# A change to a kernel

A Trainium2 kernel in Tile. Each change is traced through the code before it is run; then its result is given, and at the end why.

## The inputs

From the reference program:

~~~python
D_MODEL = 1024
BATCH = 1
SEQ = 256
DEPTH = 1
GRID_W = 64
CTX_LEN = 256
HEAD_DIM = 64
A_HEADS = 8
A_KV_HEADS = 2
A_GROUP = A_HEADS // A_KV_HEADS
WINDOW = 128
BLOCK = 128
A_SCALE = HEAD_DIM ** -0.5
MLA_HEADS = 8
MLA_NOPE = 64
MLA_ROPE = 32
MLA_V = 64
MLA_Q_LORA = 384
MLA_KV_LORA = 256
MLA_SCALE = (MLA_NOPE + MLA_ROPE) ** -0.5
A_Q_W = A_HEADS * HEAD_DIM
A_KV_W = A_KV_HEADS * HEAD_DIM
PROJ_SPLITS = (A_Q_W, A_Q_W + A_KV_W, A_Q_W + 2 * A_KV_W, A_Q_W + 2 * A_KV_W + MLA_Q_LORA,
               A_Q_W + 2 * A_KV_W + MLA_Q_LORA + MLA_KV_LORA)
PROJ_WIDTH = A_Q_W + 2 * A_KV_W + MLA_Q_LORA + MLA_KV_LORA + MLA_ROPE
MIX_WIDTH = A_HEADS * HEAD_DIM + MLA_HEADS * MLA_V
N_EXPERTS = 32
TOP_K = 4
D_FF = 1024
SWIGLU_LIMIT = 7.0
SWIGLU_ALPHA = 1.702
MOE_BLOCK = 256
ROPE_BASE = 10000.0
EPS = 1e-6
NEG_INF = -1e30
kernel_name = 'hybrid_swa_mla_moe_dit_layer'
_drawn_inputs = setup_inputs
def setup_inputs(seed: int = 0) -> dict:
    key = jax.random.key(seed)
    ks = jax.random.split(key, 24)
    f32 = jnp.float32
    L, D = DEPTH, D_MODEL
    def nrm(k, shape, scale):
        return jax.random.normal(k, shape, f32) * scale
    return {
        'x': nrm(ks[0], (BATCH, SEQ, D), 1.0),
        'c': nrm(ks[1], (BATCH, D), 1.0),
        'ctx': nrm(ks[2], (BATCH, CTX_LEN, D), 1.0),
        'c_ctx': nrm(ks[3], (D,), 1.0),
        'w_ada': nrm(ks[4], (L, D, 6 * D), 0.5 * D ** -0.5),
        'b_ada': nrm(ks[5], (L, 6 * D), 0.02),
        'g_mix_pre': 1.0 + nrm(ks[6], (L, D), 0.1),
        'g_mix_post': 1.0 + nrm(ks[7], (L, D), 0.1),
        'w_in': nrm(ks[8], (L, D, PROJ_WIDTH), D ** -0.5),
        'sink': nrm(ks[9], (L, A_HEADS), 1.0),
        'g_q_a': 1.0 + nrm(ks[10], (L, MLA_Q_LORA), 0.1),
        'w_uq': nrm(ks[11], (L, MLA_Q_LORA, MLA_HEADS * (MLA_NOPE + MLA_ROPE)), MLA_Q_LORA ** -0.5),
        'g_kv_a': 1.0 + nrm(ks[12], (L, MLA_KV_LORA), 0.1),
        'w_ukv': nrm(ks[13], (L, MLA_KV_LORA, MLA_HEADS * (MLA_NOPE + MLA_V)), MLA_KV_LORA ** -0.5),
        'w_o': nrm(ks[14], (L, MIX_WIDTH, D), MIX_WIDTH ** -0.5),
        'g_ffn_pre': 1.0 + nrm(ks[15], (L, D), 0.1),
        'g_ffn_post': 1.0 + nrm(ks[16], (L, D), 0.1),
        'w_router': nrm(ks[17], (L, D, N_EXPERTS), D ** -0.5),
        'b_router': nrm(ks[18], (L, N_EXPERTS), 0.01),
        'w_gate_up': nrm(ks[19], (L, N_EXPERTS, D, 2 * D_FF), D ** -0.5),
        'b_gate_up': nrm(ks[20], (L, N_EXPERTS, 2 * D_FF), 0.02),
        'w_down': nrm(ks[21], (L, N_EXPERTS, D_FF, D), D_FF ** -0.5),
        'b_down': nrm(ks[22], (L, N_EXPERTS, D), 0.02),
    }
def setup_inputs(seed=0):
    import zlib
    import numpy as np
    out = dict(_drawn_inputs(seed))
    spreads = {}
    factors = {'sink': 8.0, 'b_gate_up': 8.0, 'b_down': 8.0, 'g_q_a': 3.477, 'b_router': 4.927}
    for name, (base, spread) in spreads.items():
        noise = np.random.default_rng([zlib.crc32(name.encode()), seed]).standard_normal(out[name].shape)
        drawn = base * np.exp(spread * noise) if base else spread * noise
        out[name] = jnp.asarray(drawn.astype(out[name].dtype))
    for name, factor in factors.items():
        out[name] = (out[name] * factor).astype(out[name].dtype)
    return out
~~~

## The kernel

This version passes the check below. Parts that the changes do not touch are left out, as marked.

~~~python
from contextlib import ExitStack
import concourse.bass as bass
import concourse.tile as tile
from concourse import mybir
from concourse._compat import with_exitstack
F32 = mybir.dt.float32
F32R = mybir.dt.float32r
BF16 = mybir.dt.bfloat16
I32 = mybir.dt.int32
U32 = mybir.dt.uint32
AF = mybir.ActivationFunctionType
ALU = mybir.AluOpType
AX = mybir.AxisListType
PSUM = bass.MemoryType.PSUM
SP = mybir.EngineType.SP
P = 128
D = 1024
KD = D // P
T = 256
NT = T // P
E = 32
TOPK = 4
FF = 1024
CAP = 64
SLOTS = 12
# ... lines 26 to 32 stand in the diff
ALPHA = 1.702
A_SCALE = 64 ** -0.5
B_SCALE = 96 ** -0.5
NEG = -1e30
HEADS_A = [0, 4, 1, 5, 2, 6, 3, 7]
C_ID = 0
C_FOLD = C_ID + P
C_M0 = C_FOLD + CAP
# ... lines 41 to 46 left out
C_EV = C_THR + 1
C_ONE = C_EV + 1
C_END = C_ONE + P
R_CA, R_SA, R_CB, R_SB = 0, 64, 128, 160
R_SINK = 192
R_BR = 200
R_END = 232
G_ADA, G_MPRE, G_QA, G_KVA, G_FPRE, G_SINK = 0, 48, 56, 59, 61, 69
# ... lines 55 to 61 left out
def layer_kernel(ctx, tc, x, cx, cc, wadr, bada, grows, win0, winB, winC, winD, wuqa, wuqb, wukv, wo, wr, wexp, bgu, bgx, bdn, cols, rows, consts, out):
    nc = tc.nc
    V, S, G, PE = nc.vector, nc.scalar, nc.gpsimd, nc.tensor
    cst = ctx.enter_context(tc.tile_pool(name="cst", bufs=1))
    ring = ctx.enter_context(tc.tile_pool(name="ring", bufs=R1))
# ... lines 67 to 69 left out
        return ring.tile([P, 2048], F32, name="slot", tag="slot")
    def wide():
        return ring.tile([P, 2048], F32, name="slot", tag="wide", bufs=2)
# ... lines 73 to 78 left out
    con = cst.tile([P, C_END], F32, name="con")
# ... lines 80 to 87 left out
    nc.sync.dma_start(con, consts)
    ident = con[:, C_ID:C_ID + P]
    fold = con[:, C_FOLD:C_FOLD + CAP]
    iota = con[:, C_IOTA:C_IOTA + P]
    mh = cst.tile([P, 8], F32, name="mh")
    G.memset(mh, -0.5)
    ident_b = cst.tile([P, P], BF16, name="ident_b")
    V.tensor_copy(ident_b, ident)
    tri_b = cst.tile([P, P], BF16, name="tri_b")
    V.tensor_copy(tri_b, con[:, C_TRI:C_TRI + P])
    ones_b = cst.tile([P, P], BF16, name="ones_b")
    V.memset(ones_b, 1.0)
    def rsqrt_mean(ss, n, r2=None):
        r = sm.tile([P, 1], F32, name="rstd", bufs=4)
        V.tensor_scalar(r, ss, 1.0 / n, EPS, op0=ALU.mult, op1=ALU.add)
        if r2 is None:
            r2 = sm.tile([P, 1], F32, name="rstd2", bufs=4)
        G.tensor_tensor(r2, r, mh[:, 0:1], op=ALU.pow)
        return r2
    flip = [0]
    def evac(o, i):
# ... lines 109 to 111 left out
        else:
            S.copy(o, i)
    def split(hi, lo, src, late=False, eng=V):
        a = S.copy(hi, src)
        b = eng.tensor_tensor(lo, src, hi.bitcast(F32), op=ALU.subtract)
# ... lines 117 to 119 left out
    def mm3(o, lhs, rhs, start, stop):
        lh, ll = lhs
        rh, rl = rhs
        PE.matmul(o, lh, rh, start=start, stop=False, skip_group_check=True)
        PE.matmul(o, lh, rl, start=False, stop=False, skip_group_check=True)
        PE.matmul(o, ll, rh, start=False, stop=stop, skip_group_check=True)
# ... lines 126 to 129 left out
    pqa = stA.enter_context(tc.tile_pool(name="pqa", bufs=1))
    stB = ExitStack()
    pq = stB.enter_context(tc.tile_pool(name="pq", bufs=1))
# ... lines 133 to 136 left out
    stQ = ExitStack()
    psb = stQ.enter_context(tc.tile_pool(name="psb", bufs=1, space=PSUM))
    def pmm(shape=(P, 512)):
        return ps.tile(list(shape), F32, name="mm", tag="mm", bufs=4)
    def ptp(shape=(P, 4, P)):
# ... lines 142 to 149 stand in the diff
    wrs = pqa.tile([P, KD, E], F32, name="wrs")
    accs = [pqa.tile([P, D], F32, name=f"accw{i}") for i in range(3)] + [vpost]
    ct = [pqa.tile([P, D], F32, name="ct", tag="ct", bufs=2) for t in range(NT)]
    cqT = pq.tile([P, NT, 3, P], F32, name="cqT", tag="cqT")
    vg = pq.tile([P, 4, 2, 64], F32, name="vg")
    krt = pq.tile([P, 4, 32], F32, name="krt")
    ex = sm.tile([P, KD, 2], F32, name="ex", bufs=1)
    S.activation(ex, ccs, AF.Exp, scale=-1.0)
    V.tensor_scalar(ex, ex, 1.0, None, op0=ALU.add)
    V.reciprocal(ex, ex)
    silu = cst.tile([P, KD, 2], F32, name="silu")
    V.tensor_tensor(silu, ccs, ex, op=ALU.mult)
# ... lines 162 to 165 left out
    S.copy(silu4[:, :, 0:2], silu)
# ... lines 167 to 169 left out
    p1 = st1.enter_context(tc.tile_pool(name="p1", bufs=1, side="right"))
# ... lines 171 to 175 left out
    for q, n in (("a", 3), ("b", 2)):
        p1.tile([P, 2, 1152], F32R, name="ws" + q, tag="ws" + q, bufs=n)
    xraw = [a_.rearrange("p (k j c) -> p k j c", k=4, j=2) for a_ in accs]
    hTl = [p1.tile([P, KD, 2, P], F32R, name=f"hTl{w}") for w in range(2)]
    scr = held(1).rearrange("p (j d) -> p j d", j=2)
    def norm_r(w, j, late=False):
        src = toks[w][j][0]
        ss = sm.tile([P, 1], F32, name="ss", bufs=4)
        a = S.activation(scr[:, j], src, AF.Square, accum_out=ss)
# ... lines 185 to 187 left out
    def norm_t(w, j, r):
        src = toks[w][j][0]
        xn = src if w == 0 else scr[:, j]
        V.tensor_scalar(xn, src, r, None, op0=ALU.mult)
        for g in range(2):
# ... lines 193 to 195 left out
            S.copy(xraw[2 * w + g][:, :, j], p_)
    def fetch(src, n, get=any_slot):
        w = get()
        nc.sync.dma_start(w[:, 0:n], src)
        return w
    def units(tags):
        def load(src, n, use, late=False, eng=V, w=None):
            if w is None:
                w = fetch(src, n)
            m = n // len(use)
            r = []
            for i, q in enumerate(use):
                ei = eng[i] if isinstance(eng, tuple) else eng
                pool, bufs = tags[q]
                pr = pool.tile([P, 2, 1152], F32R, name="ws" + q, tag="ws" + q, bufs=bufs)
                pr = [pr[:, 0, 0:m], pr[:, 1, 0:m]]
                split(pr[0], pr[1], w[:, i * m:(i + 1) * m], late, ei)
                r.append(pr)
            return r
        return load
    def kview(us, c):
        r = []
        for u in us:
            n = u[0].shape[1] // c
            v = [x_[:, 0:n * c].rearrange("p (k c) -> p k c", c=c) for x_ in u]
            r += [[x_[:, k] for x_ in v] for k in range(n)]
        return r
    load1 = units({"a": (p1, 3), "b": (p1, 2)})
    pad = [[pmm((4, 512)) for n in range(2)] for ch in range(2)]
# ... lines 225 to 228 left out
    def ada_mm(ch, s, last):
        if 4 * ch + s in ADA_N:
            w = load_ada(ch * 4 + s)
            for k in range(2):
                for n in range(2):
                    PE.matmul(pad[ch][n], siluz[:, 2 * s + k], w[:, k, n * 512:(n + 1) * 512],
                              start=(s == 0 and k == 0), stop=(last and k == 1), skip_group_check=True)
            return
        us = load1(wadr[ch * 4 + s], 2048, "ab")
        for k in range(2):
            for q in range(2):
                for n in range(2):
                    PE.matmul(pad[ch][n], silu4[:, 2 * s + k], us[k][q][:, n * 512:(n + 1) * 512],
                              start=(s == 0 and k == 0 and q == 0), stop=(last and k == 1 and q == 1),
                              skip_group_check=True)
    for s in range(4):
        for ch in range(2):
            ada_mm(ch, s, s == 3)
# ... lines 247 to 253 stand in the diff
    nc.sync.dma_start(wrs, wr)
    ar_ = held(2).rearrange("p (j d) -> p j d", j=2)
    arow = [ar_[:, j] for j in range(2)]
    pmt = prow((P, 2, KD, 4))
    for ch in range(2):
        for n in range(2):
            evac(arow[ch][0:4, n * 512:(n + 1) * 512], pad[ch][n])
        for k in range(KD):
            PE.transpose(pmt[:, ch, k], arow[ch][0:4, k * P:(k + 1) * P], ident[0:4, 0:4])
    V.tensor_tensor(mod, pmt[:, :, :, 0:2], col[:, G_ADA:G_ADA + 16].rearrange("p (a k) -> p a k", a=2)[:, :, :, None]
                    .to_broadcast([P, 2, KD, 2]), op=ALU.add)
    V.tensor_tensor(mod, mod, pmt[:, :, :, 2:4], op=ALU.add)
    asc = cst.tile([P, KD, 2], F32, name="asc")
    V.scalar_tensor_tensor(asc, mod[:, 1], 1.0, col[:, G_MPRE:G_MPRE + 8][:, :, None].to_broadcast([P, KD, 2]),
                           op0=ALU.add, op1=ALU.mult)
    hTs = []
    def mod_x(w):
        which = toks[w][0][1]
        hi = cst.tile([P, KD, 2, P], F32R, name=f"hTh{w}", tag=f"big{w}")
        for k in range(KD):
            xf = xraw[2 * w + k // 4][:, k % 4]
            sc, bi = asc[:, k, which:which + 1], mod[:, 0, k, which:which + 1]
            V.tensor_scalar(xf, xf, sc, bi, op0=ALU.mult, op1=ALU.add)
            S.copy(hi[:, k], xf)
# ... lines 278 to 288 stand in the diff
    ckvT = [x_.rearrange("p (i k c) -> p i k c", k=2, c=P) for x_ in halves(1024, 0)]
    kv_ = held(1).bitcast(F32R)
    kTg = [kv_[:, 0:512], kv_[:, 512:1024]]
    qTg = [x_.rearrange("p (t j c) -> p t j c", t=NT, c=P) for x_ in halves(1024, 2)]
    def proj(w, ws, n):
        p_ = [pmm((P, n)) for j in range(2)]
        for k in range(KD):
            for j in range(2):
                mm3(p_[j], (hTs[w][0][:, k, j], hTs[w][1][:, k, j]), ws[k], k == 0, k == KD - 1)
        return p_
    def rope(pool, o, i, cos, sin, h, nh):
        a = pool.tile([P, nh, 2, h], F32, name=f"ra{h}{nh}", tag=f"ra{h}", bufs=1)
        b = pool.tile([P, nh, 2, h], F32, name=f"rb{h}{nh}", tag=f"rb{h}", bufs=1)
        cb = cos.rearrange("p (a h) -> p a h", h=h)[:, None].to_broadcast([P, nh, 2, h])
        V.tensor_tensor(a, i, cb, op=ALU.mult)
        for j in range(2):
            sb = sin.rearrange("p (a h) -> p a h", h=h)[:, j][:, None].to_broadcast([P, nh, h])
            V.tensor_tensor(b[:, :, j], i[:, :, 1 - j], sb, op=ALU.mult)
        o = a if o is None else o
        V.tensor_tensor(o, a, b, op=ALU.add)
        return o
    def lowrank(p_, n, dst, sl, gcol):
        ss = sm.tile([P, 1], F32, name="ss", bufs=4)
        cn = pc.tile([P, 384], F32, name="cn")
        S.activation(cn[:, 0:n], p_, AF.Square, accum_out=ss)
        r = rsqrt_mean(ss, n)
        V.tensor_scalar(cn[:, 0:n], p_, r, None, op0=ALU.mult)
        m = n // P
        pt = ptp((P, m, P))
        for k in range(m):
            PE.transpose(pt[:, k], cn[:, k * P:(k + 1) * P], ident)
        for k in range(m):
            g = col[:, gcol + k:gcol + k + 1]
            if dst is cqT:
                S.activation(dst[:, sl, k], pt[:, k], AF.Copy, scale=g)
                continue
            S.activation(dst[0][:, sl, k], pt[:, k], AF.Copy, scale=g)
            V.scalar_tensor_tensor(dst[1][:, sl, k], pt[:, k], g, dst[0].bitcast(F32)[:, sl, k], op0=ALU.mult,
                                   op1=ALU.subtract)
    def stage_b(i, p_):
        t = i - 2
        pv = p_[:, 128:256].rearrange("p (h d) -> p h d", h=2)
        S.copy(vg[:, i], pv)
        kag = pc.tile([P, 2, 2, 32], F32, name="kag")
        kin = p_[:, 0:128].rearrange("p (h a d) -> p h a d", h=2, a=2)
        if t >= 0:
            rope(pc, kag, kin, row[:, t, R_CA:R_CA + 64], row[:, t, R_SA:R_SA + 64], 32, 2)
            rope(sm, krt[:, i].rearrange("p (h a d) -> p h a d", h=1, a=2),
                 p_[:, 256:288].rearrange("p (h a d) -> p h a d", h=1, a=2), row[:, t, R_CB:R_CB + 32],
                 row[:, t, R_SB:R_SB + 32], 16, 1)
        else:
            V.tensor_copy(kag, kin)
            V.tensor_copy(krt[:, i], p_[:, 256:288])
        pt = ptp((P, P))
        PE.transpose(pt, kag.rearrange("p h a d -> p (h a d)"), ident)
        split(kTg[0][:, i * P:(i + 1) * P], kTg[1][:, i * P:(i + 1) * P], pt)
    def stage_a(t, p_):
        qg = rope(pc, None, p_.rearrange("p (h a d) -> p h a d", h=8, a=2), row[:, t, R_CA:R_CA + 64],
                  row[:, t, R_SA:R_SA + 64], 32, 8)
        qf = qg.rearrange("p h a d -> p (h a d)")
        pt = ptp()
        for j in range(4):
            PE.transpose(pt[:, j], qf[:, j * P:(j + 1) * P], ident)
        split(qTg[0][:, t], qTg[1][:, t], pt)
    ones_f = con[:, C_ONE:C_ONE + P]
    ada_n = [0]
    ada_q = []
    def ada_load(pool=None):
        ch, s = divmod(ada_n[0], 4)
        ada_n[0] += 1
        if s == 0:
            G.memset(accs[ch], 0.0)
            nc.sync.dma_start(accs[ch][0:1], bada[ch:ch + 1])
        w = slot() if pool is None else pool.tile([P, 2048], F32, name="ax", tag="ax", bufs=1)
        w = w.rearrange("p (k c) -> p k c", c=D)
        nc.sync.dma_start(w, wadr[8 + ch * 4 + s].rearrange("p (k c) -> p k c", c=D))
        ada_q.append((ch, s, w))
    def ada_do(n=1):
        for _ in range(n):
            ch, s, w = ada_q.pop(0)
            a = accs[ch]
            for k in range(2):
                sk = silu[:, 2 * s + k, 0:1]
                if (ch, s, k) in ADA_G:
                    S.activation(w[:, k], w[:, k], AF.Copy, scale=sk)
                    G.tensor_tensor(a, a, w[:, k], op=ALU.add)
                else:
                    V.scalar_tensor_tensor(a, w[:, k], sk, a, op0=ALU.mult, op1=ALU.add)
    def ada_rest(n, pool=None):
# ... lines 378 to 416 stand in the diff
    p2 = ctx.enter_context(tc.tile_pool(name="p2", bufs=1, side="right", reuse_waits="tile"))
    kTm = [[cst.tile([P, 4, 4 * P], F32R, name=f"kTm{i}", tag=f"big{i}") for i in range(2)],
           [p2.tile([P, 4, 4 * P], F32R, name=f"kTl{i}", tag=f"k{i}") for i in range(2)]]
    qTm = [p2.tile([P, 2, NT, 4, P], F32R, name=f"qTm{i}", tag=f"q{i}") for i in range(2)]
    av = st2.enter_context(tc.tile_pool(name="av", bufs=1, side="right", reuse_waits="tile"))
    vm = av.tile([P, 4, 8, 64], F32, name="vm")
    nsink = sm.tile([P, 8], F32, name="nsink", bufs=1)
    V.tensor_scalar(nsink, row[:, 0, R_SINK:R_SINK + 8], -1.0 / A_SCALE, None, op0=ALU.mult)
    sel = av.tile([P, 4, P], F32R, name="sel")
# ... lines 426 to 436 stand in the diff
        for c in range(2):
            V.tensor_copy(mask_s[64 * h:64 * h + 64, :, c],
                          mask_b[64 * c:64 * c + 64].rearrange("p (t k) -> p t k", t=NT))
    k96 = {}
    def k_mid(i):
        k96[i] = pqa.tile([P, 8, 96], F32, name="k96", tag="ct", bufs=2)
        S.copy(k96[i][:, :, 0:64], pk[i].rearrange("p (h d) -> p h d", h=8))
        S.copy(k96[i][:, :, 64:96], krt[:, i][:, None].to_broadcast([P, 8, 32]))
    def k_flip(i):
        for g in range(2):
            pt = ptp((96, 4, P))
            for j in range(4):
                PE.transpose(pt[:, j], k96[i][:, g * 4 + j], ident)
            ks = slice(i * P, (i + 1) * P)
            split(kTm[0][g][0:96, :, ks], kTm[1][g][0:96, :, ks], pt)
    wq = [fuq[0][:, 0:768], fuq[0][:, 768:1536], fuq[1][:, 0:768]]
    q96 = {}
    def q_up(n, t):
        q96[n, t] = pqa.tile([P, 4, 96], F32, name="q96", tag="ct", bufs=2)
        pq_ = prow((P, 4, 96))
        for k in range(3):
            PE.matmul(pq_, cqT[:, t, k], wq[k][:, n * 384:(n + 1) * 384], start=(k == 0), stop=(k == 2))
        rope(sm, q96[n, t][:, :, 64:96].rearrange("p h (a d) -> p h a d", a=2),
             pq_[:, :, 64:96].rearrange("p h (a d) -> p h a d", a=2), row[:, t, R_CB:R_CB + 32],
             row[:, t, R_SB:R_SB + 32], 16, 4)
        S.copy(q96[n, t][:, :, 0:64], pq_[:, :, 0:64])
    def q_flip(n, t):
        pt = ptp((96, 4, P))
        for j in range(4):
            PE.transpose(pt[:, j], q96[n, t][:, j], ident)
        split(qTm[n][0:96, 0, t], qTm[n][0:96, 1, t], pt)
    wv = []
    def v_split():
        r = slot().bitcast(F32R)
        split(r[:, 0:1024], r[:, 1024:2048], fuq[1][:, 768:1792], eng=G)
        wv.extend([[r[:, k * 512:(k + 1) * 512], r[:, 1024 + k * 512:1536 + k * 512]] for k in range(2)])
    def v_up(i):
        pv = up(i, prow(), wv).rearrange("p (h d) -> p h d", h=8)
        S.copy(vm[:, i], pv)
# ... lines 476 to 481 left out
    oT = {}
    def load_wo(i):
        w = wide()
        nc.sync.dma_start(w, wo[i])
        for k in range(2):
            wov[2 * i + k] = w[:, k * 1024:(k + 1) * 1024]
# ... lines 488 to 493 stand in the diff
        gs_[ch] = pqa.tile([P, D], F32, name="gs", tag="ct", bufs=2)
        S.dma_start(gs_[ch], bass.AP(tensor=grows.tensor, offset=grows.offset + (0 if ch == 0 else 1) * D,
                                             ap=[[0, P], [1, D]]))
    def spread1(ch):
        a, gs = accs[ch], gs_[ch]
        for n in range(2):
            sl = slice(n * 512, (n + 1) * 512)
# ... lines 501 to 508 stand in the diff
        o = vcol[:, ch - 1]
# ... lines 510 to 535 stand in the diff
            s_ = pmm((P, 512))
            PE.matmul(s_, qTm[n][0:96, 0, t, j], kTm[0][n][0:96, j], start=True, stop=True)
            V.tensor_reduce(mxs[n][:, t, j:j + 1], s_, axis=AX.X, op=ALU.max)
    def shift(g):
        m = mxs[g]
        if g == "a":
            m4 = m.rearrange("p t (h c) -> p t h c", h=2)[:, :, :, 0:4]
            V.scalar_tensor_tensor(m4, m4, -1.0, nsink.rearrange("p (h j) -> p h j", h=2)[:, None].to_broadcast([P, NT, 2, 4]),
                                   op0=ALU.mult, op1=ALU.min)
        else:
            V.tensor_scalar(m[:, :, 0:4], m[:, :, 0:4], -1.0, None, op0=ALU.mult)
        p_ = pmm((P, T))
        for t in range(NT):
            PE.transpose(p_[:, t * P:(t + 1) * P], m[:, t], ident)
        r = rows_[g] = av.tile([P, T], F32R, name="nmax", tag="nmax", bufs=2)
        S.copy(r, p_)
        if g == "a":
            for h in range(2):
                ess[h] = av.tile([P, T], F32, name=f"es{h}")
                S.activation(ess[h], r.bitcast(F32), AF.Exp, scale=A_SCALE, bias=col[:, G_SINK + h:G_SINK + h + 1])
    pT_ = {}
    pa_ = {}
    def weights(u):
        a = u < 4
        pT_[u] = [av.tile([P, 4, T], F32, name="pT", bufs=4) for h in range(2)]
        for g in range(2):
            st = [pmm((P, 2, T)) for h in range(2)]
            for kk in range(2):
                kt = 2 * g + kk
                ks = slice(kt * P, (kt + 1) * P)
                ops = []
                for h in range(2):
                    if a:
                        k_ = [x_[HALF[h], ks] for x_ in kTg]
                        q_ = [x_[HALF[h], :, u] for x_ in qTg]
                        sl, r = sel[HALF[h], u], rows_["a"][HALF[h]]
                    else:
                        n, j = divmod(2 * (u - 4) + h, 4)
                        k_ = [x_[n][0:96, j, ks] for x_ in kTm]
                        q_ = [qTm[n][0:96, i, :, j] for i in range(2)]
                        sl, r = sel[0:96, j], rows_[n][0:96]
                    ops.append([(k_[0], q_[0]), (k_[0], q_[1]), (k_[1], q_[0]), (sl, r)])
                for i in range(4):
                    for h in range(2):
                        PE.matmul(st[h][:, kk], *ops[h][i], start=(kk == 0 and i == 0), stop=(i == 3 and not (a and g)),
                                  skip_group_check=True)
                if a and g:
                    t = 3 - kt
                    for c in range(2):
                        for h in range(2):
                            PE.matmul(st[h][:, kk, t * P + c * 64:t * P + c * 64 + 64], mask_s[HALF[h], t, c],
# ... lines 587 to 600 stand in the diff
            for h in range(2):
                vs = vg[:, kt, h] if u < 4 else vm[:, kt, 2 * (u - 4) + h]
                PE.matmul(po[HALF[h], 0], vs, pT[h][:, kt], start=(kt == 0), stop=(kt == 3), skip_group_check=True)
        for h in range(2):
            PE.matmul(po[HALF[h], 1], ones_f[:, 0:64], pa[h][:, 0], start=False, stop=(u >= 4), skip_group_check=True)
        if u < 4:
            for h in range(2):
# ... lines 608 to 616 stand in the diff
                PE.matmul(y[t][n], oT[k][:, t * P:(t + 1) * P], wov[k][:, n * 512:(n + 1) * 512],
                          start=(k == 0), stop=(k == KD - 1), skip_group_check=True)
    rings2 = []
    slots = {}
    tag = {"b0": "big0", "b1": "big1", "d0": "held0", "d1": "held1", "d2": "held2"}
    def load(e, js):
        for j in js:
            q = RSEQ[len(slots) % len(RSEQ)]
            if q in "rw":
                w = slot() if q == "r" else wide()
            elif q == "x":
                w = rings2[0].tile([P, 2048], F32, name="slot2", tag="slot2")
            else:
                w = (cst if q in tag else p2).tile([P, 2048], F32, name="slot2", tag=tag.get(q, q))
            slots[e, j] = w
            nc.sync.dma_start(w, wexp[e * SLOTS + j])
    def ada(n):
        for _ in range(n):
            if ada_n[0] < 16:
                ada_load()
            if ada_q:
                ada_do()
    stM.close()
    stM.enter_context(tc.manual_schedule(engines={SP, *[getattr(mybir.EngineType, e_) for e_ in MANX]}))
    ada_load()
    ada_load()
# ... lines 643 to 731 stand in the diff
    ring2 = ctx.enter_context(tc.tile_pool(name="ring2", bufs=R2, side="right", reuse_waits="tile"))
    rings2.append(ring2)
    load(1, range(1, 4))
    load(0, range(8, 12))
    stN = ExitStack()
    nx = stN.enter_context(tc.tile_pool(name="nx", bufs=2, reuse_waits="tile"))
    masks = []
    hs = [slice(n * 512, (n + 1) * 512) for n in range(2)]
    yv = [pqa.tile([P, D], F32, name="yv", tag="ct", bufs=2) for t in range(NT)]
# ... lines 741 to 744 left out
    def sums(src, n, o=None):
        s1 = sm.tile([P, 1], F32, name="ss", bufs=4)
        V.tensor_tensor(s1, src[:, 0:1], src[:, 1:2], op=ALU.add)
# ... lines 748 to 752 left out
    def ysq(t, n):
        S.activation(sq, y[t][n], AF.Square, accum_out=ssy[t][:, n:n + 1])
    def ymul(t, n):
        V.tensor_tensor(yv[t][:, hs[n]], y[t][n], vmix[:, hs[n]], op=ALU.mult)
    def xa(t, n):
        V.scalar_tensor_tensor(xt[t][:, hs[n]], yv[t][:, hs[n]], rs[t], xt[t][:, hs[n]], op0=ALU.mult, op1=ALU.add)
        S.activation(sq, xt[t][:, hs[n]], AF.Square, accum_out=ssx[t][:, n:n + 1])
    def xb(t, n):
        p_ = pmm((P, 4, P))
        for k in range(4):
            PE.transpose(p_[:, k], xt[t][:, (n * 4 + k) * P:(n * 4 + k + 1) * P], ident)
        S.copy(hT[t][n], p_)
    def logit(t, n):
        if n == 0:
            pls[t] = pmm((P, E))
# ... lines 768 to 770 left out
    def top(t):
        lg = sm.tile([P, E], F32, name="lg")
        V.scalar_tensor_tensor(lg, pls[t], r2[t], rb, op0=ALU.mult, op1=ALU.add)
# ... lines 774 to 780 left out
        V.tensor_tensor(eq, con[:, C_E32:C_E32 + E][:, None].to_broadcast([P, TOPK, E]),
                        f8[:, :, None].to_broadcast([P, TOPK, E]), op=ALU.is_equal)
        mk = sm.tile([P, E], BF16, name="mk")
        V.tensor_reduce(mk, eq.rearrange("p j e -> p e j"), axis=AX.X, op=ALU.max)
        masks.append(mk)
        tk[t] = v8, eq
    def place(t):
        pp = pmm((P, E))
        for u_ in range(t):
            PE.matmul(pp, ones_b, masks[u_], start=(u_ == 0), stop=False)
        PE.matmul(pp, tri_b, masks[t], start=(t == 0), stop=True)
        tk["p", t] = pp
    def pos(t):
        pp = tk["p", t]
        V.scalar_tensor_tensor(posm[t], pp, 1.0, masks[t], op0=ALU.add, op1=ALU.mult)
        V.tensor_scalar(posm[t], posm[t], -1.0, None, op0=ALU.add)
    def weigh(t):
        v8, eq = tk[t]
        nv = sm.tile([P, 1], F32, name="nv")
        V.tensor_scalar(nv, v8[:, 0:1], -1.0, None, op0=ALU.mult)
        w4 = sm.tile([P, TOPK], F32, name="w4")
        sw = sm.tile([P, 1], F32, name="sw")
        S.activation(w4, v8[:, 0:TOPK], AF.Exp, bias=nv, accum_out=sw)
        V.reciprocal(sw, sw)
        V.tensor_scalar(w4, w4, sw, None, op0=ALU.mult)
        V.tensor_tensor(eq, eq, w4[:, :, None].to_broadcast([P, TOPK, E]), op=ALU.mult)
        V.tensor_reduce(wtok[t], eq.rearrange("p j e -> p e j"), axis=AX.X, op=ALU.add)
        ri = sm.tile([P, 1], F32, name="ri")
        V.reciprocal(ri, r2[t])
        V.tensor_scalar(wtr[t], wtok[t], ri, None, op0=ALU.mult)
# ... lines 811 to 814 left out
    oh0 = [sm.tile([P, 2, CAP], F32, name=f"oh{t}", bufs=1) for t in range(NT)]
    def hot(t):
        for i in range(2):
            V.tensor_scalar(oh0[t][:, i], iota[:, 0:CAP], posm[t][:, i:i + 1], r2[t], op0=ALU.is_equal, op1=ALU.mult)
    def warm(n):
        p_ = pmm((P, 2 * P))
        for i in range(n):
            PE.matmul(p_, ident_b, mask_b, start=True, stop=True)
# ... lines 823 to 832 left out
    S.dma_start(bg, bgu)
    def px_tile():
        return pm.tile([P, 4, P], F32, name="px", tag="px", bufs=1)
    class Gather:
        def __init__(self, cols_, eng, oh=None):
            self.cols, self.eng, self.ne = cols_, eng, len(cols_)
            if oh is None:
                oh = [mo.tile([P, 2, CAP], F32, name="oh", tag=f"oh{t}") for t in range(NT)]
                for i, (pos_ap, w_ap) in enumerate(cols_):
                    for t in range(NT):
                        eng.tensor_scalar(oh[t][:, i], iota[:, 0:CAP], pos_ap(t), r2[t], op0=ALU.is_equal, op1=ALU.mult)
            self.oh = oh
            self.x = mo.tile([P, KD, 2, CAP], F32, name="xg", tag="xg")
            self.ctt = []
        def pick(self, px, g):
            ne = self.ne
            for k in range(4):
                kk = g * 4 + k
                for t in range(NT):
                    PE.matmul(px[:, k, 0:ne * CAP], xt[t][:, kk * P:(kk + 1) * P],
                              self.oh[t][:, 0:ne].rearrange("p e c -> p (e c)"),
                              start=(k == 0 and t == 0), stop=(t == NT - 1), skip_group_check=True)
        def keep(self, px, g, spread=False):
            ne = self.ne
# ... lines 857 to 863 stand in the diff
        def take(self, g):
            px = px_tile()
            self.pick(px, g)
            self.keep(px, g)
        def place(self, i):
            ctt = mo.tile([P, NT, P], F32, name="ctt", tag=f"ctt{i}")
            px = px_tile()
            for t in range(NT):
                wo_ = mo.tile([P, 2, CAP], F32, name="wo_", tag=f"wo{t}", bufs=1)
                self.eng.tensor_scalar(wo_, self.oh[t][:, i][:, None].to_broadcast([P, 2, CAP]),
                                       self.cols[i][1](t), None, op0=ALU.mult)
                PE.transpose(px[:, t], wo_.rearrange("p a c -> p (a c)"), ident)
            S.copy(ctt, px[:, 0:NT])
            self.ctt.append(ctt)
    def gemm(pt, wk, lhs, ks, after=None):
        for k in ks:
            for h in range(2):
                PE.matmul(pt[HALF[h]], lhs(k), wk(k, h), start=(k == 0), stop=(k == KD - 1), skip_group_check=True)
    def pw_tile():
        return pm.tile([P, 512], F32, name="pw", tag="pw", bufs=2)
    def evict(pt, name):
        y = mo.tile([P, 512], F32, name=name, tag="gy", bufs=GYB)
        S.copy(y, pt)
        return y
    def flip_z(gu):
        pf = pm.tile([P, 4, 2, CAP], F32, name="pf", tag="pf", bufs=1)
# ... lines 890 to 892 left out
    def swiglu(pf, bias, actT, c):
        z = mo.tile([P, 4, 2, CAP], F32, name="z")
        V.tensor_tensor(z, pf, bias[:, :, :, None].to_broadcast([P, 4, 2, CAP]), op=ALU.add)
        zg, zl = z[:, :, 0], z[:, :, 1]
        V.tensor_scalar(zg, zg, LIMIT, None, op0=ALU.min)
        sg = mo.tile([P, 4, CAP], F32, name="sg")
        S.activation(sg, zg, AF.Sigmoid, scale=ALPHA)
        V.tensor_scalar(zl, zl, LIMIT, -LIMIT, op0=ALU.min, op1=ALU.max)
        V.tensor_tensor(sg, zg, sg, op=ALU.mult)
        V.scalar_tensor_tensor(actT[:, 4 * c:4 * c + 4], zl, 1.0, sg, op0=ALU.add, op1=ALU.mult)
    def scatter(y, ctt, last=False):
        for t in range(NT):
            for n in range(2):
                PE.matmul(acc[t][n], ctt[HALF[n], t], y[HALF[n]], start=False, stop=last, skip_group_check=True)
    def act_tile():
        return mo.tile([P, KD, CAP], F32, name="actT")
# ... lines 909 to 911 left out
    def pre(p, eng=G, oh=None):
        es = (2 * p, 2 * p + 1)
        g = Gather([(lambda t, e=e: posm[t][:, e:e + 1], lambda t, e=e: wtr[t][:, e:e + 1]) for e in es], eng, oh)
        for i, e in enumerate(es):
# ... lines 916 to 920 left out
    def first(t):
# ... lines 922 to 925 left out
        for n in range(2):
            PE.matmul(acc[t][n], wT, bd[:, n * 512:(n + 1) * 512], start=True, stop=False, skip_group_check=True)
    bd = mo.tile([E, D], F32, name="bd", tag="xg")
    S.dma_start(bd, bdn)
    g0 = pre(0, V, oh0)
# ... lines 931 to 937 stand in the diff
    flag = cst.tile([P, 1], F32, name="flag")
    cnt = cst.tile([1, 1], I32, name="cnt")
    def count():
        mk3 = []
        for t in range(NT):
# ... lines 943 to 946 left out
        for t in range(NT):
            PE.matmul(px[0:NL, 0:1], mk3[t].rearrange("p a e -> p (a e)"), ones_b[:, 0:1], start=(t == 0),
                      stop=(t == NT - 1), skip_group_check=True)
        V.tensor_tensor(flag[0:NL], px[0:NL, 0:1], con[0:NL, C_THR:C_THR + 1], op=ALU.is_gt)
        PE.matmul(px[0:1, 1:2], flag[0:NL], con[0:NL, C_ONE:C_ONE + 1], start=True, stop=True,
                  skip_group_check=True)
# ... lines 953 to 977 left out
    def loads(n):
        for q in order[:n]:
            if q not in slots:
                load(q[0], (q[1],))
    G_(0, 0, LOW)
    G_(0, 0, HIGH)
    for e in range(E):
        loads(12 * e + 12)
        nxt = e + 1 < E
        if e == 0:
# ... lines 988 to 996 left out
            for i in range(2):
                g0.place(i)
# ... lines 999 to 1022 left out
    def finish():
        ssy = [sm.tile([P, 2], F32, name="ssy") for t in range(NT)]
        f = [slot() for t in range(NT)]
        for t in range(NT):
            for n in range(2):
                S.activation(f[t][:, D + n * 512:D + n * 512 + 512], acc[t][n], AF.Square, accum_out=ssy[t][:, n:n + 1])
# ... lines 1029 to 1042 left out
        before = ov[:, NL:NL + 1]
# ... lines 1044 to 1095 left out
def _layout(i):
# ... lines 1097 to 1110 left out
    kb = np.concatenate([win[:, :, 512:768], win[:, :, 1408:1440]], 2).reshape(2, 4, P, 288)
# ... lines 1112 to 1149 left out
    con = np.zeros((P, C_END), f)
# ... lines 1151 to 1181 left out
~~~

## The check

Each version is built for the chip and then run in the instruction-level simulator with its race detector on. The run must end, and the outputs must be finite and agree with the reference within bounds. A version can fail by a data race, a semaphore race, a deadlock, NaN or inf, wrong values, a read of memory that it has not written, or a refusal by the build. The simulator fills memory that was never written with NaN and refuses most reads of bytes that still belong to an earlier tile. Tile gives a tile its slot at its first write; tiles of one tag take their slots in the order in which the code first writes them, while other ready work may be reordered; a deadlock over slots is found when the kernel is built.

## Change 1, to the kernel above

~~~diff
--- before.py
+++ after.py
@@ -26,7 +26,7 @@
 R1 = 3
 R2 = 4
 RSEQ = ("d0", "d1", "d2", "r", "r", "r", "k0", "q0", "b0", "k1", "q1", "b1", "w", "w", "x", "x", "x", "x")
-ADA_G = {(c, s, 0) for c in (1, 2, 3) for s in range(4)}
+ADA_G = set()
 ADA_N = {0, 4, 2, 3, 7}
 EPS = 1e-6
 LIMIT = 7.0
@@ -142,8 +142,6 @@
         return psb.tile(list(shape), F32, name="tp", tag="tp", bufs=2)
     def prow(shape=(P, 512)):
         return psb.tile(list(shape), F32, name="pr", tag="pr", bufs=2)
-    onesr = pqa.tile([P, P], F32R, name="onesr")
-    S.copy(onesr, con[:, C_ONE:C_ONE + P])
     mask_b = pqa.tile([P, 2 * P], BF16, name="mask_b")
     V.tensor_copy(mask_b, con[:, C_M0:C_M0 + 2 * P])
     row = pqa.tile([P, NT, R_END], F32, name="row")
@@ -247,7 +245,7 @@
         if s < 2:
             load_x(0, s)
     nc.sync.dma_start(col, cols)
-    fC = fetch(winC, 2048)
+    fB = [fetch(winB[i], 1152) for i in range(2)]
     load_x(1, 0)
     load_x(1, 1)
     nc.sync.dma_start(row, rows)
@@ -278,11 +276,10 @@
             (G if k % 4 == 3 else V).tensor_tensor(hTl[w][:, k], xf, hi.bitcast(F32)[:, k], op=ALU.subtract)
         hTs.append((hi, hTl[w]))
     mod_x(0)
-    wC = kview(load1(None, 2048, "ab", w=fC), 256)
+    wB = kview(load1(None, 1152, "a", w=fB[0]) + load1(None, 1152, "b", eng=G, w=fB[1]), 288)
     for j in range(2):
         norm_t(1, j, norm_r(1, j))
     mod_x(1)
-    wB = kview(load1(winB[0], 1152, "a", True) + load1(winB[1], 1152, "b", True, G), 288)
     def halves(n, i):
         r = held(i).bitcast(F32R)
         return [r[:, i * n:(i + 1) * n] for i in range(2048 // n)]
@@ -378,39 +375,60 @@
         for _ in range(n):
             ada_load(pool)
             ada_do()
+    HALF = [slice(0, CAP), slice(CAP, P)]
+    mxs = {"a": pq.tile([P, NT, P], F32, name="mxa")}
+    G.memset(mxs["a"], 0.0)
+    def top_a(j, t):
+        s_ = [pmm((P, 512)) for h in range(2)]
+        kb = 3 - t
+        for h in range(2):
+            PE.matmul(s_[h][:, kb * P:(kb + 1) * P], ident_b, mask_b[:, t * P:(t + 1) * P], start=True, stop=False,
+                      skip_group_check=True)
+        for h in range(2):
+            PE.matmul(s_[h], qTg[0][HALF[h], t, j], kTg[0][HALF[h]], start=False, stop=True, skip_group_check=True)
+        for h in range(2):
+            V.tensor_reduce(mxs["a"][:, t, 64 * h + j:64 * h + j + 1], s_[h], axis=AX.X, op=ALU.max)
+    fA = [fetch(win0[i], 2048) for i in range(2)]
     for w in range(2):
-        for j, p_ in enumerate(proj(w, wC, 256)):
-            lowrank(p_, 256, ckvT, 2 * w + j, G_KVA)
+        for j, p_ in enumerate(proj(w, wB, 288)):
+            stage_b(2 * w + j, p_)
+    wA = kview(load1(None, 2048, "aa", w=fA[0]) + load1(None, 2048, "ba", w=fA[1]), 512)
     ada_load(p1)
-    fA = [fetch(win0[i], 2048) for i in range(2)]
+    fC = fetch(winC, 2048)
     fD = [fetch(winD[i], 1536) for i in range(2)]
+    pA = proj(1, wA, 512)
+    for j in range(2):
+        stage_a(j, pA[j])
     ada_do()
-    wA = kview(load1(None, 2048, "aa", w=fA[0]) + load1(None, 2048, "ba", w=fA[1]), 512)
+    wC = kview(load1(None, 2048, "ab", w=fC), 256)
     ada_load(p1)
     fkv = fetch(wukv, 1024, wide)
     fuq = [fetch(wuqa, 1536, wide)]
     for w in range(2):
-        for j, p_ in enumerate(proj(w, wB, 288)):
-            stage_b(2 * w + j, p_)
+        for j, p_ in enumerate(proj(w, wC, 256)):
+            lowrank(p_, 256, ckvT, 2 * w + j, G_KVA)
+        for t in range(NT):
+            top_a(w, t)
     ada_do()
     ada_load(p1)
     fuq += [fetch(wuqb, 1792, wide)]
     wD = kview(load1(None, 1536, "ba", w=fD[0]) + load1(None, 1536, "bb", w=fD[1]), 384)
-    pA = proj(1, wA, 512)
+    pD = proj(1, wD, 384)
+    for j in range(2):
+        lowrank(pD[j], 384, cqT, j, G_QA)
+    for t in range(NT):
+        top_a(2, t)
     ada_do()
     ada_load(p1)
-    pD = proj(1, wD, 384)
-    ada_do()
-    for j in range(2):
-        stage_a(j, pA[j])
-    for j in range(2):
-        lowrank(pD[j], 384, cqT, j, G_QA)
     ws = kview(load1(None, 1024, "a", w=fkv), 512)
     def up(i, p_, ws):
         for k in range(2):
             mm3(p_, (ckvT[0][:, i, k], ckvT[1][:, i, k]), ws[k], k == 0, k == 1)
         return p_
-    pk = [up(i, prow() if i < 2 else pmm(), ws) for i in range(4)]
+    for t in range(NT):
+        top_a(3, t)
+    ada_do()
+    pk = {i: up(i, prow() if i < 2 else pmm(), ws) for i in (2, 3, 0, 1)}
     st1.close()
     stC.close()
     st2 = ExitStack()
@@ -426,11 +444,9 @@
     for h in range(2):
         hp = slice(64 * h, 64 * h + 64)
         S.copy(sel[hp], ident[hp, 64 * h:64 * h + 4][:, :, None].to_broadcast([64, 4, P]))
-    mxs = {}
     def clear(g):
         mxs[g] = av.tile([P, NT, P], F32, name="mx", tag="mx", bufs=2)
         G.memset(mxs[g], 0.0)
-    clear("a")
     clear(0)
     mask_s = av.tile([P, NT, 2, P], BF16, name="mask_s")
     for h in range(2):
@@ -488,6 +504,7 @@
     vmix = accs[0]
     rb = cst.tile([P, E], F32, name="rb")
     vcol = cst.tile([P, 2, KD], F32, name="vcol")
+    wrt = accs[1][:, 512:512 + E]
     wrb = accs[1][:, 0:KD * E].rearrange("p (k e) -> p k e", e=E)
     gs_ = {}
     def spread0(ch):
@@ -501,8 +518,9 @@
             p_ = pmm((P, 512))
             PE.matmul(p_, ones_f, a[:, sl], start=True, stop=True)
             V.tensor_tensor(a[:, sl], p_, gs[:, sl], op=ALU.mult)
+    pcol = {}
     def column(ch):
-        p_ = pmm((P, KD))
+        pcol[ch] = p_ = pmm((P, KD))
         for k in range(KD):
             PE.matmul(p_[:, k:k + 1], accs[ch][:, k * P:(k + 1) * P], ones_f[:, 0:1], start=(k == 0), stop=(k == KD - 1),
                       skip_group_check=True)
@@ -510,26 +528,16 @@
         if ch == 1:
             V.tensor_copy(o, p_)
             V.tensor_tensor(wrb, wrs, o[:, :, None].to_broadcast([P, KD, E]), op=ALU.mult)
-            p_ = pmm((P, E))
-            for k in range(KD):
-                PE.matmul(p_, ones_f, wrb[:, k], start=(k == 0), stop=(k == KD - 1))
-            V.tensor_tensor(rb, p_, row[:, 0, R_BR:R_BR + E], op=ALU.add)
+            V.tensor_reduce(wrt, wrb.rearrange("p k e -> p e k"), axis=AX.X, op=ALU.add)
         else:
             V.scalar_tensor_tensor(o, p_, 1.0, col[:, G_FPRE:G_FPRE + KD], op0=ALU.add, op1=ALU.mult)
             V.tensor_tensor(wrs, wrs, o[:, :, None].to_broadcast([P, KD, E]), op=ALU.mult)
-    HALF = [slice(0, CAP), slice(CAP, P)]
+    def router_bias():
+        p_ = pmm((P, E))
+        PE.matmul(p_, ones_f, wrt, start=True, stop=True)
+        V.tensor_tensor(rb, p_, row[:, 0, R_BR:R_BR + E], op=ALU.add)
     rows_ = {}
     ess = {}
-    def top_a(j, t):
-        s_ = [pmm((P, 512)) for h in range(2)]
-        kb = 3 - t
-        for h in range(2):
-            PE.matmul(s_[h][:, kb * P:(kb + 1) * P], ident_b, mask_b[:, t * P:(t + 1) * P], start=True, stop=False,
-                      skip_group_check=True)
-        for h in range(2):
-            PE.matmul(s_[h], qTg[0][HALF[h], t, j], kTg[0][HALF[h]], start=False, stop=True, skip_group_check=True)
-        for h in range(2):
-            V.tensor_reduce(mxs["a"][:, t, 64 * h + j:64 * h + j + 1], s_[h], axis=AX.X, op=ALU.max)
     def top_b(h):
         n, j = divmod(h, 4)
         for t in range(NT):
@@ -587,14 +595,14 @@
                                       ident_b[HALF[h], HALF[h]], start=False, stop=True, skip_group_check=True)
             for h in range(2):
                 S.activation(pT_[u][h][:, 2 * g:2 * g + 2], st[h], AF.Exp, scale=A_SCALE if a else B_SCALE)
+        adds(u)
     def adds(u):
         pa_[u] = [av.tile([P, 2, T], F32, name="pa", bufs=3) for h in range(2)]
         for h in range(2):
-            eng, pa = (V if h else G), pa_[u][h]
-            eng.tensor_tensor(pa, pT_[u][h][:, 0:2], pT_[u][h][:, 2:4], op=ALU.add)
-            eng.tensor_tensor(pa[:, 0], pa[:, 0], pa[:, 1], op=ALU.add)
+            pa = pa_[u][h]
+            G.tensor_tensor(pa, pT_[u][h][:, 0:2], pT_[u][h][:, 2:4], op=ALU.add)
+            G.tensor_tensor(pa[:, 0], pa[:, 0], pa[:, 1], op=ALU.add)
     def values(u):
-        adds(u)
         pT, pa = pT_.pop(u), pa_.pop(u)
         po = pmm((P, 2, T))
         for kt in range(4):
@@ -608,9 +616,10 @@
                 PE.matmul(po[HALF[h], 1], sel.bitcast(F32)[:, u, 0:64], ess[h], start=False, stop=True,
                           skip_group_check=True)
         rz = av.tile([P, T], F32, name="rz", bufs=1)
-        V.reciprocal(rz, po[:, 1])
         oT[u] = av.tile([P, T], F32, name="of", bufs=OFB)
-        V.tensor_tensor(oT[u], po[:, 0], rz, op=ALU.mult)
+        for c in ([slice(0, P), slice(P, T)] if u == 7 else [slice(0, T)]):
+            V.reciprocal(rz[:, c], po[:, 1, c])
+            V.tensor_tensor(oT[u][:, c], po[:, 0, c], rz[:, c], op=ALU.mult)
     def mix(k):
         for t in range(NT):
             for n in range(2):
@@ -643,89 +652,88 @@
     v_split()
     k_mid(2)
     k_mid(3)
-    for i in (2, 3):
-        top_a(i - 2, 0)
-        k_flip(i)
-        top_a(i - 2, 1)
+    shift("a")
+    weights(0)
+    k_flip(2)
     k_mid(0)
+    weights(1)
+    k_flip(3)
     k_mid(1)
-    for i in (0, 1):
-        top_a(i + 2, 0)
-        k_flip(i)
-        top_a(i + 2, 1)
+    values(0)
+    k_flip(0)
+    q_up(0, 0)
     v_up(0)
-    q_up(0, 0)
-    v_up(1)
-    shift("a")
-    clear(1)
-    weights(0)
-    q_flip(0, 0)
-    q_up(0, 1)
-    v_up(2)
-    ada(1)
-    weights(1)
-    v_up(3)
-    q_flip(0, 1)
-    q_up(1, 0)
-    values(0)
     ada(1)
     weights(2)
+    k_flip(1)
+    q_up(0, 1)
+    values(1)
+    q_flip(0, 0)
+    v_up(1)
+    q_up(1, 0)
+    ada(1)
+    weights(3)
+    q_flip(0, 1)
+    q_up(1, 1)
+    values(2)
+    v_up(2)
     q_flip(1, 0)
-    q_up(1, 1)
-    values(1)
+    clear(1)
+    v_up(3)
+    load_wo(0)
+    q_flip(1, 1)
+    load_wo(1)
     ada(1)
-    load_wo(0)
-    weights(3)
-    q_flip(1, 1)
-    values(2)
-    load_wo(1)
     load(0, range(0, 3))
+    top_b(0)
     open_y()
+    mix(0)
+    values(3)
+    top_b(1)
+    spread0(0)
+    top_b(2)
+    top_b(3)
     ada(1)
-    top_b(0)
-    mix(0)
-    spread0(0)
-    top_b(1)
-    top_b(2)
+    mix(1)
+    load_wo(2)
+    shift(0)
+    top_b(4)
+    top_b(5)
+    mix(2)
+    column(1)
+    weights(4)
     ada(1)
-    column(1)
-    top_b(3)
-    mix(1)
-    values(3)
+    top_b(6)
+    top_b(7)
+    mix(3)
+    load_wo(3)
     ada(1)
-    load_wo(2)
-    top_b(4)
-    shift(0)
-    mix(2)
+    router_bias()
+    spread1(0)
+    shift(1)
+    weights(5)
     ada(1)
-    weights(4)
-    spread1(0)
-    top_b(5)
-    mix(3)
-    ada(1)
-    load_wo(3)
-    weights(5)
-    top_b(6)
     values(4)
-    column(2)
-    top_b(7)
-    mix(4)
-    ada(2)
-    shift(1)
-    spread0(3)
-    values(5)
     ada(1)
     weights(6)
+    mix(4)
     ada(1)
+    column(2)
+    values(5)
+    spread0(3)
+    ada(1)
+    load(0, range(3, 6))
+    weights(7)
     mix(5)
+    ada(1)
+    values(6)
+    load(0, range(6, 8))
+    load(1, range(0, 1))
+    ada(1)
+    mix(6)
     assert ada_n[0] == 16 and not ada_q
-    load(0, range(3, 8))
-    load(1, range(0, 1))
-    weights(7)
-    values(6)
+    values(7)
     spread1(3)
-    mix(6)
-    values(7)
     mix(KD - 1)
     st2.close()
     stB.close()
@@ -857,7 +865,7 @@
             for k in range(4):
                 kk = g * 4 + k
                 o, i = self.x[:, kk, 0:ne].rearrange("p e c -> p (e c)"), px[:, k, 0:ne * CAP]
-                if spread and k % 2:
+                if spread:
                     V.tensor_scalar(o, i, vcol[:, 1, kk:kk + 1], vcol[:, 0, kk:kk + 1], op0=ALU.mult, op1=ALU.add)
                 else:
                     S.activation(o, i, AF.Identity, scale=vcol[:, 1, kk:kk + 1], bias=vcol[:, 0, kk:kk + 1])
@@ -931,7 +939,7 @@
     pxs = [acc[0][g].rearrange("p (k c) -> p k c", c=P) for g in range(2)]
     for g in range(2):
         g0.pick(pxs[g], g)
-        g0.keep(pxs[g], g, True)
+        g0.keep(pxs[g], g, g == 0)
     for t in range(NT):
         weigh(t)
     NL = 3 * E
~~~

### Trace

1. Hunks in order.
 - `ADA_G = set()`: every ada product goes to VectorE.
 - `onesr` removed (512 B per partition in `pqa`).
 - `fC` prefetch becomes two `fB` fetches (ring slots). `wB` split moves ahead of `mod_x(1)` and loses `late`.
 - `HALF` and `top_a` move up; `mxs["a"]` moves from `av` tag `mx` to `pq` (1 KiB).
 - Projections reordered B, A, C, D (tags `wsa`, `wsb`, `ax`, banks `mm`, `tp`); `pk` becomes a dict in order 2, 3, 0, 1.
 - `clear("a")` dropped.
 - New `wrt` in `accs[1]`; `pcol`; `router_bias` split from `column(1)`.
 - `adds(u)` moves into `weights(u)`, all on GpSimd (tag `pa`, bufs=3).
 - `values(7)` normalises in two column halves.
 - The attention/MLA/mix sequence is reordered (tags `ct`, `pT`, `pa`, `nmax`, `of`, `slot`, `wide`).
 - `keep` uses VectorE for g=0 and ScalarE for g=1.

2. Weight tags during projections, `a` 3 bufs and `b` 2 bufs. `wB` takes a, b. `wA` takes a, a, b, a, so its third `a` needs `wB`'s `a`; both `proj(w, wB, 288)` calls precede that split in the code. `wC` takes a, b after `proj(1, wA, 512)`. `wD` takes b, a, b, b: three `b` against two slots. Is that a cycle? The first `b` holds k=0,1, and `proj` runs k in ascending order, so its release needs only those early matmuls, not the last split. The line is also unchanged. Shapes: 1152/288 = 4 k per unit, 8 in all; 768/384 = 2 per `wD` unit, 8 in all.

3. `ax` has one buffer. The calls run load, do, load, do, load, do, load, do, so four chunks (ch 0) finish before `st1.close()`. `accs[0]` was `xraw[0]`; `mod_x(0)` is traced before its memset. For `wide`, `fuqb` may wait for `fkv`, released by `ws`; `ws` depends on neither `fuqb` nor the ada load behind it. The body of `any_slot` is left out, so its exact choice of ring cannot be formed.

4. Early `top_a`: who writes its inputs? `kTg` is filled for i=0..3 by all `stage_b` calls, `qTg` for t=0,1 by `stage_a`, both before `top_a(0, 0)`. `mxs["a"]` gets its memset at creation. Js are w=0, 1, then 2, then 3: all eight columns are covered before `shift("a")`. `held(1)` formerly served `scr`, whose last readers in `norm_t(1, j)` come earlier. Each `top_a` takes two `mm` banks, whose reductions depend on nothing later. In the bank, the mask matmul's start clears the bits, and the full-width matmul adds on the 128 masked columns and overwrites the rest, as the Trainium skill's PSUM page states.

5. `pk[2]`, `pk[3]` sit in `mm`, `pk[0]`, `pk[1]` in `pr`. `k_mid(2)`, `k_mid(3)` free the former before `weights(0)`; `k_mid(0)`, `k_mid(1)` precede `q_up(0,0)` and `v_up(0)`, the next `prow` users. Dict indexing matches `pk[i]`.

6. Tag `ct`, two slots, walked: k96[2], k96[3]; k96[0] after `k_flip(2)`; k96[1] after `k_flip(3)`; q96(0,0) after `k_flip(0)`; q96(0,1) after `k_flip(1)`; q96(1,0) after `q_flip(0,0)`; q96(1,1) after `q_flip(0,1)`; gs[0], gs[3] after the last q_flips. Every release precedes its successor.

7. Can `pa` deadlock? Two tiles per u, three slots. `weights(0)` uses #1, #2; `weights(1)` uses #3, and #4 must wait for #1, read in `values(0)`, which comes later. GpSimd then stalls. Between them PE runs `k_flip(3)`, whose split uses ScalarE and VectorE; `values(0)` needs only #1, #2, finished. So PE reaches the release. Middle trip: `weights(5)` writes #11, #12; #12 waits for #9, read in `values(4)`. The intervening `ada(1)` queues a GpSimd memset of `accs[3]` behind the stall, but its `ada_do` consumes ch 2, and `values(4)` needs neither. Last: `weights(7)` #16 waits for #13, released in `values(6)`; `mix(5)` and the ada step between use no GpSimd result newer than that. No cycle arises. The second `tensor_tensor` in `adds` stays elementwise on each core's own partitions, and both operands are SBUF, legal for GpSimd.

8. `pT`, four slots, two per u: `weights(2)` follows `values(0)`, `weights(3)` follows `values(1)`, `weights(4)` and `weights(5)` follow `values(3)`, `weights(6)` follows `values(4)`, `weights(7)` follows `values(5)`. `nmax`: a, 0, then 1 after `weights(3)` has read a. `of`: three outstanding at `values(2)`, as in the old order; `values(3)` follows `mix(0)`, so three again.

9. ada counts. Chunks 4, 5 are loaded up front. The new list has twelve `ada(1)`: loads 6..15 in the first ten, does 4..15 in all twelve; the assertion holds. Ch 1 ends at the fourth, before `column(1)`; ch 2 at the eighth, before `column(2)`; ch 3 at the twelfth, before `spread1(3)`. Ring `slot`: chunk 8 needs the `wv` slot, and all four `v_up` calls precede the third `ada(1)`. `load(0, range(3, 6))` takes three ring slots while chunks 14, 15 are unconsumed. It blocks SP, but the remaining ada steps load nothing (`ada_n[0] < 16` is false), and their data was queued earlier, so VectorE frees them.

10. `wide`: `load_wo(0)` and `load_wo(1)` follow all four `q_up`; `load_wo(2)` follows `mix(1)`; `load_wo(3)` follows `mix(3)`. `load(0, range(0, 3))` takes held0..2 after `v_up(3)` and `weights(3)`, the last readers. Later loads reach k0, q0, big0, past `weights(5)`. All `prow`/`ptp` users precede `open_y()`.

11. Does `wrt` overlap `wrb`? `wrb` is columns 0..255, `wrt` 512..543, both after the matmuls that read `accs[1]`, because the V copy of `p_` waits for them. Summing over k first, then one ones-matmul over partitions, equals the eight accumulated matmuls up to fp32 order. `wrb` reads `wrs` before `column(2)` scales it. `router_bias()` precedes the router's use of `rb`.

12. `values(7)`: slices 0:128 and 128:256 cover all of T. `keep` on VectorE has one PSUM input and two fp32 pointer scalars: legal, same affine. Space grows about 512 B in the early phase; the total cannot be formed. `onesr` has no reader in the printed lines.

13. No fault follows from the printed lines. The riskiest new access is the write of a fourth `pa` tile inside `weights(1)`; `values(0)`, which needs only the first two, closes it. The residue is unseen slot choice and space. Forecast: the version should pass.

Verdict before the run: it passes the check (chance of passing: 82 in 100).

### Result

The version passed the check. It also gave the right result on a Trainium2 chip.

## Why change 1 passed

A near version deadlocked:

~~~text
DeadlockException: Deadlock detected!
Tile slot_1264 (needed by I-1265, InstDMACopy from kernel.py::361) is waiting for a slot of tag 'slot' (without tag= or offset=, a tile's tag is its name) of pool 'ring' (bufs=3); all of that tag's slots are held by slot_1051, slot_1053, slot_1055.
Tile pr_1145 (needed by I-1146, InstMatmult from kernel.py::474) is waiting for a slot of tag 'pr' (without tag= or offset=, a tile's tag is its name) of pool 'psb' (bufs=2); all of that tag's slots are held by pr_1003, pr_1010.
If the tiles on a line above must be live at the same time, raise bufs= for their tag or give some of them another tag.
  line 1186, in kernel: with tile.TileContext(nc, **_TC) as tc:
~~~

From that version to this one:

~~~diff
--- before.py
+++ after.py
@@ -656,21 +656,21 @@
     weights(0)
     k_flip(2)
-    q_up(0, 0)
+    k_mid(0)
     weights(1)
     k_flip(3)
-    k_mid(0)
+    k_mid(1)
     values(0)
-    q_flip(0, 0)
-    k_mid(1)
+    k_flip(0)
+    q_up(0, 0)
     v_up(0)
     ada(1)
     weights(2)
-    k_flip(0)
+    k_flip(1)
     q_up(0, 1)
     values(1)
+    q_flip(0, 0)
     v_up(1)
-    k_flip(1)
+    q_up(1, 0)
     ada(1)
-    q_up(1, 0)
     weights(3)
     q_flip(0, 1)
@@ -683,12 +683,12 @@
     load_wo(0)
     q_flip(1, 1)
-    values(3)
     load_wo(1)
     ada(1)
     load(0, range(0, 3))
+    top_b(0)
     open_y()
-    top_b(0)
+    mix(0)
+    values(3)
     top_b(1)
-    mix(0)
     spread0(0)
     top_b(2)
~~~

The place closest to breaking is tag `pr` (bufs=2). `pk[0]` and `pk[1]` are the two tiles taken with `prow()`, and only `k_mid(0)` and `k_mid(1)` read them.

In the passing order both `k_mid` calls stand before `q_up(0, 0)`, the first later `prow` user, so each slot has a release that needs nothing from `q_up`.

The near version calls `q_up(0, 0)` before `k_mid(0)`. Its matmul into `pq_` needs a `pr` slot, as the message says of `pr_1145`; the holders `pr_1003` and `pr_1010` are `pk[0]` and `pk[1]`, the last two `prow()` tiles written before it in the code. `k_mid(0)` would free one, but it writes `k96[0]`, tag `ct`, and `q96[0, 0]`, also `ct`, now comes earlier in the code. Tiles of one tag are first written in code order, and `q96[0, 0]` is written only from `pq_`. That closes the cycle.

The `slot_1264` line is likely a consequence: an ada load waits for slots freed by work behind the stall.

The deciding rule is the stated first-write order plus the slot count in the code; the message shows the held slots. The near version, caught at build, gave no program. The passing order also ran correctly on a chip.

The trace in hindsight. The forecast was right. Step 5 decided it: "`k_mid(0)`, `k_mid(1)` precede `q_up(0,0)` and `v_up(0)`, the next `prow` users", which is the order the near version broke. Step 6 walked the `ct` order that closes the near version's cycle. Step 13 named the fourth `pa` tile as riskiest; the near run stuck on `pr` and `slot`, not there. The result settles the doubts left on unprinted lines: `any_slot` in step 3 and the space total in step 12. Step 8 leaned on `OFB`, whose value is not printed, and on the old order.

To carry over. When calls are reordered around a small PSUM tag, list each tile still holding a slot and check that its last reader precedes the next user in the code, including through any second tag both calls write in code order.
